# A change to a kernel

A Trainium2 kernel in raw Bass. Each change is traced through the code before it is run; then its result is given, and at the end why.

## The inputs

From the reference program:

~~~python
D_MODEL = 1024
BATCH = 1
SEQ = 256
DEPTH = 2
RET_HEADS = 4
RET_HEAD_DIM = D_MODEL // 8
D_RET = RET_HEADS * RET_HEAD_DIM
RET_CHUNK = 128
ROPE_BASE = 10000.0
POOL_WINDOWS = (2, 4, 8, 16)
POOL_GROUPS = 4
POOL_GROUP_DIM = D_MODEL // 8
D_POOL = POOL_GROUPS * POOL_GROUP_DIM
POOL_OUT_GROUP_DIM = D_MODEL // POOL_GROUPS
D_CONV = D_MODEL // 2
CONV_WIDTH = 31
D_FF = 2816
N_BRANCHES = 3
EPS = 1e-6
D_IN = 4 * D_RET + D_POOL + 2 * D_CONV + N_BRANCHES * D_MODEL
kernel_name = "hybrid_retention_pool_conformer_macaron"
_drawn_inputs = setup_inputs
def setup_inputs(seed: int = 0) -> dict:
    key = jax.random.key(seed)
    ks = jax.random.split(key, 24)
    f32 = jnp.float32
    L, D = DEPTH, D_MODEL
    def nrm(k, shape, scale):
        return jax.random.normal(k, shape, f32) * scale
    def gain(k, shape):
        return 1.0 + 0.05 * jax.random.normal(k, shape, f32)
    return {
        "x": jax.random.normal(ks[0], (BATCH, SEQ, D), f32),
        "positions": jnp.broadcast_to(jnp.arange(SEQ, dtype=jnp.int32)[None, :], (BATCH, SEQ)),
        "norm_ffn1": gain(ks[1], (L, D)),
        "w_ffn1_in": nrm(ks[2], (L, D, 2 * D_FF), D ** -0.5),
        "w_ffn1_out": nrm(ks[3], (L, D_FF, D), D_FF ** -0.5),
        "norm_mix": gain(ks[4], (L, D)),
        "w_in": nrm(ks[5], (L, D, D_IN), D ** -0.5),
        "gate_bias": nrm(ks[6], (L, N_BRANCHES * D), 0.02),
        "w_ret_out": nrm(ks[7], (L, D_RET, D), D_RET ** -0.5),
        "w_pool": nrm(ks[8], (L, POOL_GROUPS, POOL_GROUP_DIM, POOL_OUT_GROUP_DIM), POOL_GROUP_DIM ** -0.5),
        "pool_scale": gain(ks[9], (L, D)),
        "conv_w": nrm(ks[10], (L, CONV_WIDTH, D_CONV), CONV_WIDTH ** -0.5),
        "conv_b": nrm(ks[11], (L, D_CONV), 0.02),
        "conv_ln_g": gain(ks[12], (L, D_CONV)),
        "conv_ln_b": nrm(ks[13], (L, D_CONV), 0.02),
        "w_conv_out": nrm(ks[14], (L, D_CONV, D), D_CONV ** -0.5),
        "w_out": nrm(ks[15], (L, D, D), D ** -0.5),
        "norm_ffn2": gain(ks[16], (L, D)),
        "w_ffn2_in": nrm(ks[17], (L, D, 2 * D_FF), D ** -0.5),
        "w_ffn2_out": nrm(ks[18], (L, D_FF, D), D_FF ** -0.5),
        "norm_final": gain(ks[19], (D,)),
    }
def setup_inputs(seed=0):
    import zlib
    import numpy as np
    out = dict(_drawn_inputs(seed))
    spreads = {}
    factors = {'gate_bias': 8.0, 'conv_b': 3.251, 'conv_ln_b': 7.02}
    for name, (base, spread) in spreads.items():
        noise = np.random.default_rng([zlib.crc32(name.encode()), seed]).standard_normal(out[name].shape)
        drawn = base * np.exp(spread * noise) if base else spread * noise
        out[name] = __import__('jax').numpy.asarray(drawn.astype(out[name].dtype))
    for name, factor in factors.items():
        out[name] = (out[name] * factor).astype(out[name].dtype)
    return out
~~~

## The kernel

This version passes the check below. Parts that the changes do not touch are left out, as marked.

~~~python
from contextlib import ExitStack
import concourse.bass as bass
import numpy as np
from concourse import mybir
ALU = mybir.AluOpType
ACT = mybir.ActivationFunctionType
F32 = mybir.dt.float32
F32R = mybir.dt.float32r
BF16 = mybir.dt.bfloat16
I32 = mybir.dt.int32
U8 = mybir.dt.uint8
U16 = mybir.dt.uint16
P = 128
L = 2
D = 1024
S = 256
T = S // P
KT = D // P
F = 2816
FT = F // P
FB = F // 256
HEADS, DH = 4, 128
GROUPS = 4
CH = 4
TAPS = 31
PAD = TAPS - 1
NB = 512
EPS = 1e-6
ROPE_BASE = 10000.0
WINDOWS = (2, 4, 8, 16)
OUT_CHUNKS = [list(range(4)), [4, 5]] + [list(range(k, k + 4)) for k in range(6, FT, 4)]
FFN_CHUNKS = FB + len(OUT_CHUNKS)
MIX = FFN_CHUNKS
(M_A, M_B, M_Q, M_K, M_V, M_G, M_P, M_GATE_POOL, _, M_POOL, M_GATE_RET, _, M_RET, M_GATE_CONV, _,
 M_CONV, M_OUT, _) = range(MIX, MIX + 18)
FFN2 = MIX + 18
CHUNKS = FFN2 + FFN_CHUNKS
HALVES = 2 * CHUNKS
ALL_HALVES = L * HALVES
HALF_AT = 2048
HALF = P * HALF_AT
STEP = S + NB
FIRST_SIZE = KT + KT * STEP
W_IN_BLOCK = {M_A: 5, M_B: 6, M_Q: 0, M_K: 1, M_V: 2, M_G: 3, M_P: 4, M_GATE_POOL: 9,
              M_GATE_POOL + 1: 10, M_GATE_RET: 7, M_GATE_RET + 1: 8, M_GATE_CONV: 11,
              M_GATE_CONV + 1: 12}
POOLED, RET, CONV = 0, 1, 2
GATE_OF = {POOLED: 1, RET: 0, CONV: 2}
M_GATE = [M_GATE_POOL, M_GATE_RET, M_GATE_CONV]
M_BRANCH = [M_POOL, M_RET, M_CONV]
RAWS = 7
HIGHS = 5
FIRST = 4
QUARTERS = 4 * FIRST
HALF_SIZE = dict.fromkeys(range(CHUNKS), 2048)
HALF_SIZE[FB + 1] = HALF_SIZE[FFN2 + FB + 1] = 1024
HALF_SIZE[M_POOL] = 512
IN_BANK = {g: g % 2 for g in range(FB)}
IN_BANK |= {FFN2 + b: b % 2 for b in range(FB)}
IN_BANK |= {g: (g - MIX) % 2 for g in range(MIX, M_POOL)}
IN_BANK |= {M_GATE_RET: 1, M_GATE_RET + 1: 0, M_GATE_CONV: 1, M_GATE_CONV + 1: 0}
def out_bank(n):
    return 1 - n
PAR_GAIN = {0: 0, 1: KT, 3: 2 * KT}
PAR_CONV_W = 3 * KT
PAR_CONV_B = PAR_CONV_W + CH * TAPS
PAR_LN_G = PAR_CONV_B + CH
PAR_LN_B = PAR_LN_G + CH
PARAMS = PAR_LN_B + CH
TWO_PI_PARTS = []
_rest = 2 * np.pi
for _ in range(3):
    _e = 2.0 ** (np.floor(np.log2(_rest)) - 7)
    TWO_PI_PARTS.append(float(np.floor(_rest / _e) * _e))
    _rest -= TWO_PI_PARTS[-1]
TWO_PI_PARTS.append(float(np.float32(_rest)))
ANGLES_READY = 1 + T + 2 + len(TWO_PI_PARTS) + 1
ROUND = 1.5 * 2.0 ** 23
PI_BELOW = 3.1415925
NORM_AT = {0: 0, 1: 1, 3: 2}
SEAM = {key: i for i, key in enumerate([(0, 1), (0, 3), (1, 0), (1, 1), (1, 3)])}
ADDS_BEFORE = {0: CHUNKS - 1, 1: MIX - 1, 3: FFN2 - 1}
def trunk(nc, x_in, positions, weights_in, gate_bias, pool_scale, norm_final, params, ident_in,
          inv_freq_in, decay_in, band_in, first_in, out):
    with ExitStack() as ctx:
        def sb(name, shape, dt=F32):
            return ctx.enter_context(nc.sbuf_tensor(name, shape, dt))
        def sem(name):
            return ctx.enter_context(nc.semaphore(name))
        x = sb("x", [P, T, D])
        operands_at = nc.sbuf_base
        xT_hi = sb("xT_hi", [P, KT, S], F32R)
        xT_lo = sb("xT_lo", [P, KT, S], F32R)
        sideT_hi = sb("sideT_hi", [P, 4, S], F32R)
        sideT_lo = sb("sideT_lo", [P, 4, S], F32R)
        squares = sb("squares", [P, D], BF16)
        ident = sb("ident", [P, P])[:]
        decay = sb("decay", [P, HEADS, S])
        band = sb("band", [P, GROUPS, S + P])
        par = sb("par", [P, L, PARAMS])
        scale_row = sb("scale_row", [P, D])
        cos = sb("cos", [P, T, DH // 2])
        sin = sb("sin", [P, T, 2, DH // 2])
        inv_freq = sb("inv_freq", [P, DH // 2])
        pos = sb("pos", [P, T], I32)
        posf = sb("posf", [P, T])
        small = sb("small", [P, 8])
        meansq = sb("meansq", [P, T])
        meansq_eps = sb("meansq_eps", [P, T])
        rs = sb("rs", [P, T])
        half_rs = sb("half_rs", [P, T])
        end_small = sb("end_small", [P, 7, T])
        end_meansq = end_small[:, 0:3, :]
        end_eps, end_part, end_total, end_rs = (end_small[:, i, :] for i in range(3, 7))
        head_sumsq = sb("head_sumsq", [P, T, HEADS])
        head_meansq = sb("head_meansq", [P, T, HEADS])
        head_meansq_eps = sb("head_meansq_eps", [P, T, HEADS])
        head_rs = sb("head_rs", [P, T, HEADS])
        ln_stats = sb("ln_stats", [P, T, 6])
        ln_mean_var = sb("ln_mean_var", [P, T, 2])
        ln_small = sb("ln_small", [P, 3, T])
        ln_var, ln_rstd, ln_shift = (ln_small[:, i, :] for i in range(3))
        arena_from = nc.sbuf_base
        ring_at = operands_at + -(-(arena_from - operands_at) // 256) * 256
        end = [ring_at]
# ... lines 126 to 153 left out
        ua = place("ua", [P, T, NB])
        ub = place("ub", [P, T, NB])
        qk = place("qk", [P, 2, T, NB])
        v = place("v", [P, T, NB])
        g_silu = place("g_silu", [P, T, NB])
        pin = place("pin", [P, T, NB])
# ... lines 160 to 181 left out
        acc = ctx.enter_context(nc.psum_tensor("acc", [P, T, 2, NB], F32))
        tr = ctx.enter_context(nc.psum_tensor("tr", [P, 2, NB], F32))
        ret = ctx.enter_context(nc.psum_tensor("ret", [P, T, NB], F32))
        x_landed = [sem(f"x_landed{t}") for t in range(T)]
        ident_landed = sem("ident_landed")
        par_landed = sem("par_landed")
        pos_landed = sem("pos_landed")
        tables_landed = sem("tables_landed")
        raw_landed = [sem(f"raw_landed{i}") for i in range(RAWS)]
        first_landed = [sem(f"first_landed{i}") for i in range(QUARTERS)]
        bias_landed = sem("bias_landed")
        scale_landed = sem("scale_landed")
        stored = sem("stored")
        hi_split = sem("hi_split")
        lo_split = sem("lo_split")
        first_hi = sem("first_hi")
        first_lo = sem("first_lo")
        first_x_hi = sem("first_x_hi")
        first_x_lo = sem("first_x_lo")
        pool_scaled = sem("pool_scaled")
        front_used = sem("front_used")
        mm_done = sem("mm_done")
        taken = [[sem(f"acc_taken{t}{b}") for b in (0, 1)] for t in range(T)]
        tr_full = sem("tr_full")
        tr_taken = [sem(f"tr_taken{b}") for b in (0, 1)]
        x_hi_ready = sem("x_hi_ready")
        x_lo_ready = sem("x_lo_ready")
        x_split = sem("x_split")
        x_turned = [sem(f"x_turned{c}") for c in (0, 1)]
        x_joined = sem("x_joined")
        hT_hi_ready = sem("hT_hi_ready")
        hT_lo_ready = sem("hT_lo_ready")
        h_split = sem("h_split")
        h_turned = sem("h_turned")
        h_whole = sem("h_whole")
        silu_ready = sem("silu_ready")
        meansq_ready = sem("meansq_ready")
        eps_added = sem("eps_added")
        rs_ready = sem("rs_ready")
        pow_done = sem("pow_done")
        u_ready = sem("u_ready")
        u_split = sem("u_split")
        u_turned = [sem(f"u_turned{t}") for t in range(T)]
        u_whole = sem("u_whole")
        pad_zero = sem("pad_zero")
        conv_step = sem("conv_step")
        rot_step = sem("rot_step")
        rot_ready = sem("rot_ready")
        qk_split = sem("qk_split")
        qk_turned = [sem(f"qk_turned{t}") for t in range(T)]
        qk_whole = sem("qk_whole")
        ret_split = sem("ret_split")
        ret_turned = [sem(f"ret_turned{t}") for t in range(T)]
        ret_whole = sem("ret_whole")
        ret_lo_ready = sem("ret_lo_ready")
        inner_done = sem("inner_done")
        head_sumsq_ready = sem("head_sumsq_ready")
        head_meansq_ready = sem("head_meansq_ready")
        head_eps_added = sem("head_eps_added")
        head_rs_ready = sem("head_rs_ready")
        ret_ready = sem("ret_ready")
        side_hi_ready = sem("side_hi_ready")
        conv_lo_ready = sem("conv_lo_ready")
        yn_split = sem("yn_split")
        yn_turned = [sem(f"yn_turned{t}") for t in range(T)]
        yn_joined = sem("yn_joined")
        conv_active = sem("conv_active")
        gate_ready = sem("gate_ready")
        merged_ret = sem("merged_ret")
        merged_all = sem("merged_all")
        merged_split = sem("merged_split")
        merged_turned = [sem(f"merged_turned{c}") for c in (0, 1)]
        merged_joined = sem("merged_joined")
        merged_lo_ready = sem("merged_lo_ready")
        ln_stats_ready = sem("ln_stats_ready")
        ln_mean_ready = sem("ln_mean_ready")
        ln_var_ready = sem("ln_var_ready")
        ln_rstd_ready = sem("ln_rstd_ready")
        ln_shift_ready = sem("ln_shift_ready")
        constants_set = sem("constants_set")
        setup_dve = sem("setup_dve")
        setup_act = sem("setup_act")
        end_meansq_ready = sem("end_meansq_ready")
        end_summed = sem("end_summed")
        end_eps_added = sem("end_eps_added")
        end_totalled = sem("end_totalled")
        end_rs_ready = sem("end_rs_ready")
        end_weighted = sem("end_weighted")
        end_added = sem("end_added")
        end_parted = sem("end_parted")
        out_ready = [sem(f"out_ready{n}") for n in (0, 1)]
        PRODUCT = {}
        USE_OF_BANK = {}
        TURN = {}
        uses = [[0, 0] for _ in range(T)]
        def gain(l, norm, k):
            return par[:, l, PAR_GAIN[norm] + k:PAR_GAIN[norm] + k + 1]
        def piece(l, norm, t, c):
            return 4 * SEAM[l, norm] + 2 * t + c
        def moved(l, t, c):
            return 3 * l + 2 * t + c - 1
        def tokens(t):
            return slice(t * P, (t + 1) * P)
        def columns(n):
            return slice(n * NB, (n + 1) * NB)
        def bank(name):
            return tr[:, TURN[name] % 2, :]
        def first_x(k):
            return first[:, KT + k * STEP:KT + k * STEP + S]
        def first_weights(i):
            if i < KT:
                return first[:, KT + i * STEP + S:KT + (i + 1) * STEP]
            return raw[:, i // 4, columns(i % 4)]
        def first_gain(k):
            return first[:, k:k + 1]
        def splits(hf):
            return hf - FIRST + 1
        def loads(hf):
            return hf // RAWS + (hf % RAWS >= FIRST)
        def size(hf):
            return HALF_SIZE[hf // 2 % CHUNKS]
        def wait_half_used(e, hf):
            l, g, second = hf // HALVES, hf // 2 % CHUNKS, hf % 2
            if g == M_POOL:
                e.wait_ge(mm_done, PRODUCT[l, g, 1, second])
            elif second:
                e.wait_ge(mm_done, PRODUCT[l, g, 1, 1 if (l, g, 1, 1) in PRODUCT else 0])
            else:
                e.wait_ge(front_used, l * (CHUNKS - 1) + g + (g < M_POOL))
        def wait_product(e, l, g, t, n=0):
            e.wait_ge(mm_done, PRODUCT[l, g, t, n])
        def wait_acc_taken(e, l, g, t, n=0):
            b, before = USE_OF_BANK[l, g, t, n]
            e.wait_ge(taken[t][b], before + 1)
        def wait_tr_full(e, name):
            e.wait_ge(tr_full, TURN[name] + 1)
        def wait_tr_taken(e, name):
            e.wait_ge(tr_taken[TURN[name] % 2], TURN[name] // 2 + 1)
        def load_step(e, k):
            a, b = (KT + k * STEP if k else 0), KT + (k + 1) * STEP
            e.dma_start(first[:, a:b], first_in[P * a:P * b].rearrange("(p n) -> p n", p=P)
                        ).then_inc(first_landed[k], 16)
        block = ctx.enter_context(nc.Block())
        @block.tensor
        def _(pe):
            def done(mm, key):
                mm.then_inc(mm_done, 1)
                PRODUCT[key] = len(PRODUCT) + 1
            def wait_acc_free(l, g, t, n, b):
                before = uses[t][b]
                USE_OF_BANK[l, g, t, n] = b, before
                uses[t][b] += 1
                pe.wait_ge(taken[t][b], before)
            def wait_tr_free(name):
                k = len(TURN)
                TURN[name] = k
                pe.wait_ge(tr_taken[k % 2], k // 2)
            def product(o, lhs, rhs, first, last):
                (a_hi, a_lo), (b_hi, b_lo) = lhs, rhs
                nc.tensor.matmul(o, a_hi, b_hi, start=first, stop=False)
                nc.tensor.matmul(o, a_hi, b_lo, start=False, stop=False)
                return nc.tensor.matmul(o, a_lo, b_hi, start=False, stop=last)
            def weights(hf, a, n):
                s = slice(a, a + n)
                return w_hi[:, hf % HIGHS, s], w_lo[:, hf % RAWS, s]
            def xT(k, t):
                return xT_hi[:, k, tokens(t)], xT_lo[:, k, tokens(t)]
            def in_block(l, g, t, norm=None, mid={}):
                b = IN_BANK[g]
                wait_acc_free(l, g, t, 0, b)
                for k in range(KT):
# ... lines 353 to 357 left out
                    mm = product(acc[:, t, b, :], xT(k, t), weights(hf, k % 4 * NB, NB),
                                 k == 0, k == KT - 1)
                    if t == 1 and k == 3:
                        mm.then_inc(front_used, 1)
                    if k == KT - 1:
                        done(mm, (l, g, t, 0))
                    if k in mid:
                        mid[k]()
            def first_blocks():
                for g in (0, 1):
# ... lines 368 to 370 left out
                    for k in range(KT):
                        w_high, w_low = weights(2 * g + k // 4, k % 4 * NB, NB)
                        if g == k == 0:
                            pe.wait_ge(first_x_hi, 1)
                        pe.wait_ge(first_hi, KT * g + k + 1)
# ... lines 376 to 383 left out
                        pe.wait_ge(first_lo, KT * g + k + 1)
                        for t in range(T):
                            mm = nc.tensor.matmul(acc[:, t, b, :], xT_hi[:, k, tokens(t)], w_low,
                                                  start=False, stop=k == KT - 1)
                            if k == KT - 1:
                                done(mm, (0, g, t, 0))
                        if k == 3:
                            mm.then_inc(front_used, 1)
# ... lines 392 to 396 left out
            def wide(l, g, use, t, lhs, ks, first, last, mid={}):
                m = len(ks) // 2
                for n in (0, 1):
# ... lines 400 to 403 left out
                    for i, k in enumerate(ks):
# ... lines 405 to 407 left out
                        mm = product(acc[:, t, b, :], lhs(k, t),
                                     weights(hf, i % m * D + n * NB, NB),
                                     first and i == 0, closed and i == len(ks) - 1)
                        if t == 1 and n == 1 and i == m - 1:
                            mm.then_inc(front_used, 1)
                        if i == len(ks) - 1 and (last or t == n == 1):
                            done(mm, (l, g, t, n if last else 0))
                        if (n, i) in mid:
                            mid[n, i]()
            def transpose4(name, sources):
                wait_tr_free(name)
                for i, s in enumerate(sources):
                    mm = nc.tensor.transpose(bank(name)[:, i * P:(i + 1) * P], s, ident)
                mm.then_inc(tr_full, 1)
# ... lines 422 to 460 left out
            def last_products(l, g, ks):
                m = len(ks) // 2
                for i, k in enumerate(ks):
                    hf = l * HALVES + 2 * g + i // m
                    mm = product(acc[:, 1, out_bank(0), :], hT(k, 1), weights(hf, i % m * D, NB),
                                 False, i == len(ks) - 1)
                done(mm, (l, g, 1, 0))
                for part in (0, 1):
                    for i, k in enumerate(ks):
                        hf = l * HALVES + 2 * g + i // m
                        mm = product(ret[:, part, 0:256], hT(k, 1),
                                     weights(hf, i % m * D + NB + part * 256, 256),
                                     i == 0, i == len(ks) - 1)
                    done(mm, (l, g, 1, 1 + part))
            def side(k, t):
                return sideT_hi[:, k, tokens(t)], sideT_lo[:, k, tokens(t)]
            def pooled(l, i):
# ... lines 478 to 483 left out
                for c in (0, 1):
# ... lines 485 to 488 left out
                    nc.tensor.matmul(o[:, P:S], pin[:, 1, s], band[:, grp, S:S + P],
                                     start=True, stop=True)
                    mm = nc.tensor.matmul(o[:, 0:reach], pin[:, 0, s], band[:, grp, 0:reach],
                                          start=False, stop=True, skip_group_check=True)
                mm.then_inc(tr_full, 1)
            def scores(l, hd):
                name = ("scores", l, hd)
                pe.wait_ge(qk_whole, (l + 1) * 2 * T)
                wait_tr_free(name)
                nc.tensor.matmul(bank(name)[:, 0:S], qkT[:, 1, hd, 0:P], qkT[:, 0, hd, :],
                                 start=True, stop=True)
                nc.tensor.matmul(bank(name)[:, S:S + P], qkT[:, 1, hd, P:S], qkT[:, 0, hd, P:S],
                                 start=True, stop=True).then_inc(tr_full, 1)
            def inner(l, hd):
                wait_tr_taken(pe, ("scores", l, hd))
                for t in range(T):
                    wait_acc_taken(pe, l, M_V, t)
                s = slice(hd * P, (hd + 1) * P)
                nc.tensor.matmul(ret[:, 0, s], st[:, hd % 2, 0:P], v[:, 0, s],
                                 start=True, stop=True)
                nc.tensor.matmul(ret[:, 1, s], st[:, hd % 2, P:S], v[:, 0, s],
                                 start=True, stop=False)
                nc.tensor.matmul(ret[:, 1, s], st[:, hd % 2, S:S + P], v[:, 1, s],
                                 start=False, stop=True).then_inc(inner_done, 1)
            def pool_product(l):
                for t in range(T):
                    for n in (0, 1):
                        b = out_bank(n)
                        hf = l * HALVES + 2 * M_POOL + n
                        wait_acc_free(l, M_POOL, t, n, b)
                        if t == 0:
                            pe.wait_ge(lo_split, splits(hf))
                        wait_tr_taken(pe, ("pooled", l, n))
                        for grp in (2 * n, 2 * n + 1):
                            c = (grp - 2 * n) * 256
                            mm = product(acc[:, t, b, c:c + 256], side(grp, t),
                                         weights(hf, c, 256), True, True)
                        done(mm, (l, M_POOL, t, n))
            def mixer(l):
                two_blocks(l, M_A, 1)
                in_block(l, M_Q, 0)
                in_block(l, M_Q, 1)
                in_block(l, M_K, 0)
                in_block(l, M_K, 1)
                in_block(l, M_V, 0)
                in_block(l, M_V, 1)
                in_block(l, M_G, 0)
                in_block(l, M_G, 1)
                in_block(l, M_P, 0)
                in_block(l, M_P, 1, mid={3: lambda: scores(l, 0), 5: lambda: scores(l, 1)})
                in_block(l, M_GATE_POOL, 0, mid={3: lambda: inner(l, 0), 4: lambda: inner(l, 1),
                                                 5: lambda: pooled(l, 0),
                                                 7: lambda: pooled(l, 1)})
                in_block(l, M_GATE_POOL, 1, mid={3: lambda: scores(l, 2), 5: lambda: scores(l, 3)})
                in_block(l, M_GATE_POOL + 1, 0, mid={3: lambda: inner(l, 2),
                                                     5: lambda: inner(l, 3)})
                in_block(l, M_GATE_POOL + 1, 1)
                pool_product(l)
                in_block(l, M_GATE_RET, 0)
                in_block(l, M_GATE_RET, 1)
                in_block(l, M_GATE_RET + 1, 0)
                in_block(l, M_GATE_RET + 1, 1)
                for t in range(T):
                    pe.wait_ge(ret_lo_ready, l * T + t + 1)
                    wide(l, M_RET, M_RET, t, side, range(4), True, True)
                in_block(l, M_GATE_CONV, 0)
                in_block(l, M_GATE_CONV, 1, mid={4: lambda: turn_y(l, 0), 5: lambda: turn_y(l, 1)})
                in_block(l, M_GATE_CONV + 1, 0)
                in_block(l, M_GATE_CONV + 1, 1)
                pe.wait_ge(conv_lo_ready, l * T + 1)
                wide(l, M_CONV, M_CONV, 0, side, range(4), True, True)
                pe.wait_ge(conv_lo_ready, l * T + 2)
                wide(l, M_CONV, M_CONV, 1, side, range(4), True, True,
                     {(0, 1): lambda: turn_merged(l)})
                wait_tr_taken(pe, ("m", l))
                wide(l, M_OUT, M_OUT, 0, xT, range(4), True, False)
                pe.wait_ge(merged_lo_ready, moved(l, 0, 1) + 1)
                wide(l, M_OUT + 1, M_OUT, 0, xT, range(4, 8), False, True)
                for c in (0, 1):
                    pe.wait_ge(merged_lo_ready, moved(l, 1, c) + 1)
                    wide(l, M_OUT + c, M_OUT, 1, xT, range(4 * c, 4 * c + 4), c == 0, c == 1)
            def keep_busy(n):
                one = nc.const_aps.tensor(1.0, (P, 1), BF16)
                for _ in range(n):
                    nc.tensor.matmul(ret[:, 0, :], one.broadcast_to([P, P]),
                                     one.broadcast_to([P, NB]), start=True, stop=True)
            keep_busy(9)
            for l in range(L):
                ffn(l, 0, (l, 1))
                mixer(l)
                ffn(l, 1, (l + 1, 0) if l + 1 < L else None)
        @block.sync
        def _(sp):
            def turn_h(l, f, b):
                at = (2 * l + f) * FB + b
                sp.wait_ge(h_split, T * (at + 1))
                sp.wait_ge(h_whole, at)
                sp.dma_start_transpose(hT_planes[:].rearrange("p a (g n) -> p (a g) n", n=P),
                                       h_planes[:].rearrange("p a k t n -> p (a k t n)")
                                       ).then_inc(h_turned, 16)
            def turn_x(l, norm, t, c):
                at = piece(l, norm, t, c)
                sp.wait_ge(x_split, at + 1)
                if at > 1:
                    sp.wait_ge(x_joined, at - 1)
                sp.dma_start_transpose(xT_planes[c][:].rearrange("p a (g n) -> p (a g) n", n=P),
                                       x_planes[c].rearrange("p a k n -> p (a k n)")
                                       ).then_inc(x_turned[c], 16)
            def turn_u(l, t):
                sp.wait_ge(u_split, l * T + t + 1)
                sp.dma_start_transpose(qkT_planes[:, t].rearrange("p a h n -> p (a h) n"),
                                       qk_planes[:, t].rearrange("p a h n -> p (a h n)")
                                       ).then_inc(u_turned[t], 16)
            def turn_qk(l, i, t):
                at = 2 * T * l + T * i + t
                sp.wait_ge(qk_split, at + 1)
                if at >= T:
                    sp.wait_ge(qk_whole, at - T + 1)
                sp.dma_start_transpose(qkT_planes[:, t].rearrange("p a h n -> p (a h) n"),
                                       qk_planes[:, t].rearrange("p a h n -> p (a h n)")
                                       ).then_inc(qk_turned[t], 16)
            def turn_merged(l, t, c):
                sp.wait_ge(merged_split, moved(l, t, c) + 1)
                if t == c == 1:
                    sp.wait_ge(merged_joined, moved(l, 0, 1) + 1)
                sp.dma_start_transpose(retT_planes[:, c].rearrange("p a h n -> p (a h) n"),
                                       ret_planes[:, c].rearrange("p a h n -> p (a h n)")
                                       ).then_inc(merged_turned[c], 16)
            def turn_yn(l, t):
                sp.wait_ge(yn_split, l * T + t + 1)
                sp.dma_start_transpose(retT_planes[:, t].rearrange("p a h n -> p (a h) n"),
                                       ret_planes[:, t].rearrange("p a h n -> p (a h n)")
                                       ).then_inc(yn_turned[t], 16)
            def turn_ret(l, t):
                sp.wait_ge(ret_split, l * T + t + 1)
                sp.dma_start_transpose(retT_planes[:, t].rearrange("p a h n -> p (a h) n"),
                                       ret_planes[:, t].rearrange("p a h n -> p (a h n)")
# ... lines 626 to 632 stand in the diff
                sp.dma_start(raw[:, i // 4, s], half_in(i // 4)[:, s]
                             ).then_inc(first_landed[i], 16)
            def load_x(t):
                sp.dma_start(x[:, t, :], x_in.rearrange("a (t p) d -> p (a t) d", p=P)[:, t, :]
                             ).then_inc(x_landed[t], 16)
            load_x(0)
            for hf in range(FIRST, ALL_HALVES):
                if hf == FIRST + 2:
                    load_x(1)
                if hf >= RAWS:
                    wait_half_used(sp, hf - RAWS)
                n = size(hf)
                sp.dma_start(raw[:, hf % RAWS, 0:n], half_in(hf)[:, 0:n]
                             ).then_inc(raw_landed[hf % RAWS], 16)
                if hf % HALVES == 2 * FFN2:
                    turn_merged(hf // HALVES, 0, 1)
                    turn_merged(hf // HALVES, 1, 0)
                if hf % HALVES == 2 * FFN2 + 1:
                    turn_merged(hf // HALVES, 1, 1)
                for at, norm in ((0, 0), (MIX, 1), (FFN2, 3)):
                    if (hf // HALVES, norm) in SEAM:
                        for ahead, t, c in ((2, 0, 0), (2, 0, 1), (3, 1, 0), (3, 1, 1)):
                            if hf % HALVES == 2 * at + ahead:
                                turn_x(hf // HALVES, norm, t, c)
                l, g = hf // HALVES, (hf % HALVES - RAWS - 1) // 2
                for f in (0, 1):
                    if hf % 2 == 0 and f * FFN2 <= g < f * FFN2 + FB:
                        turn_h(l, f, g - f * FFN2)
                for t in range(T):
                    if hf % HALVES == 2 * M_B + t + RAWS:
                        turn_u(l, t)
                    if hf % HALVES == 2 * M_K + RAWS:
                        turn_qk(l, 0, t)
                    if hf % HALVES == 2 * M_V + RAWS:
                        turn_qk(l, 1, t)
                    if hf % HALVES == 2 * M_POOL + 1 + RAWS:
                        turn_ret(l, t)
                    if hf % HALVES == 2 * M_GATE_CONV + 1 + RAWS:
                        turn_yn(l, t)
            for t in range(T):
                sp.wait_ge(out_ready[1], t + 1)
                sp.dma_start(out.rearrange("a (t p) d -> p (a t) d", p=P)[:, t, columns(1)],
                             weighted[:, t, columns(1)]).then_inc(stored, 16)
            sp.wait_ge(stored, 16 * 2 * T)
# ... lines 677 to 682 stand in the diff
                n = size(hf)
                act.wait_ge(raw_landed[hf % RAWS], 16 * loads(hf))
                if hf // 2 % CHUNKS == M_POOL:
                    act.wait_ge(pool_scaled, 2 * (hf // HALVES) + hf % 2 + 1)
                if hf >= HIGHS:
                    wait_half_used(act, hf - HIGHS)
                nc.scalar.copy(w_hi[:, hf % HIGHS, 0:n], raw[:, hf % RAWS, 0:n]
                               ).then_inc(hi_split, 1)
            def cast_first(i):
                hf, s = i // 4, columns(i % 4)
                act.wait_ge(first_landed[i], 16)
                nc.scalar.copy(w_hi[:, hf, s], first_weights(i)).then_inc(first_hi, 1)
            def first_x_high(k):
                act.wait_ge(first_landed[k], 16)
                nc.scalar.activation(xT_hi[:, k, :], first_x(k), ACT.Copy, scale=first_gain(k)
                                     ).then_inc(x_hi_ready, 1)
            def wait_x(l, norm, t, c):
                if l == 0 and norm == 0:
                    act.wait_ge(x_landed[t], 16)
                elif norm == 0:
                    wait_acc_taken(act, l - 1, FFN2 + FB, t, c)
                else:
                    wait_acc_taken(act, l, FB if norm == 1 else M_OUT, t, c)
            def split_x(l, norm, t, c):
                wait_x(l, norm, t, c)
                act.wait_ge(x_turned[c], 16 * (piece(l, norm, t, c) // 2))
                nc.scalar.copy(x_planes[c],
                               x[:, t, columns(c)].bitcast(U16)
                               .rearrange("p (k n a) -> p a k n", k=4, a=2)).then_inc(x_split, 1)
            def x_high(l, norm, t, c):
                act.wait_ge(x_joined, piece(l, norm, t, c) + 1)
                for i in range(4):
                    k = 4 * c + i
                    nc.scalar.activation(xT_hi[:, k, tokens(t)], x_whole[:, i, :],
                                         ACT.Copy, scale=gain(l, norm, k)
                                         ).then_inc(x_hi_ready, 1)
            def square(l, norm, t):
                for c in (0, 1):
                    wait_x(l, norm, t, c)
                at = l * 6 + 2 * NORM_AT[norm] + t
                if at:
                    act.wait_ge(meansq_ready, at)
                nc.scalar.activation(squares[:], x[:, t, :], ACT.Square, scale=D ** -0.5,
                                     accum_out=meansq[:, t:t + 1]).then_inc(meansq_ready, 1)
            def split_h(l, f, b, t):
                at = (2 * l + f) * FB + b
                wait_acc_taken(act, l, f * FFN2 + b, t)
                act.wait_ge(h_turned, 16 * at)
                nc.scalar.copy(h_planes[:, :, :, t, :],
                               h[:, t, :].bitcast(U16).rearrange("p (k n a) -> p a k n", k=2, a=2)
                               ).then_inc(h_split, 1)
            def h_high(l, f, b):
                act.wait_ge(h_whole, (2 * l + f) * FB + b + 1)
                nc.scalar.copy(hT_hi[:, 2 * b:2 * b + 2, :], hT_whole[:]).then_inc(hT_hi_ready, 1)
            def silu(l, f, b, t):
                g = f * FFN2 + b
                if b == 0:
                    act.wait_ge(rs_ready, l * 6 + 4 * f + t + 1)
                else:
                    wait_acc_taken(act, l, g - 1, t)
                wait_product(act, l, g, t)
                nc.scalar.activation(silu_gate[:, t, :], acc[:, t, IN_BANK[g], 0:256],
                                     ACT.Silu, scale=rs[:, t:t + 1]).then_inc(silu_ready, 1)
            def seam(l, norm, hf):
                split_x(l, norm, 0, 0)
                split_x(l, norm, 0, 1)
                square(l, norm, 0)
                x_high(l, norm, 0, 0)
                cast(hf + 1)
                cast(hf + 2)
                x_high(l, norm, 0, 1)
                split_x(l, norm, 1, 0)
                split_x(l, norm, 1, 1)
                cast(hf + 3)
                x_high(l, norm, 1, 0)
                square(l, norm, 1)
                x_high(l, norm, 1, 1)
                cast(hf + 4)
            def ffn(l, f, after):
                g0 = f * FFN2
# ... lines 763 to 866 left out
            def head_squares(l, t):
                act.wait_ge(inner_done, l * HEADS + HEADS)
                for hd in range(HEADS):
                    s = slice(hd * P, (hd + 1) * P)
                    nc.scalar.activation(squares[:, t * NB + hd * P:t * NB + (hd + 1) * P],
                                         ret[:, t, s], ACT.Square,
# ... lines 873 to 1014 left out
            for k in range(1, KT):
                first_x_high(k)
                cast_first(k)
            for i in range(KT, QUARTERS):
# ... lines 1019 to 1049 left out
            last_square(1, slice(NB, NB + 256), 1)
            store(1)
        @block.vector
        def _(dve):
# ... lines 1054 to 1069 left out
            def first_x_low(k):
                if k == 0:
                    dve.wait_ge(first_landed[k], 16)
# ... lines 1073 to 1222 left out
            def rotary(l, i, t):
                g = (M_Q, M_K)[i]
                a = acc[:, t, IN_BANK[g], :].rearrange("p (h s n) -> p h s n", h=HEADS, s=2)
                r = rot[:].rearrange("p a n -> p (a n)")[:, 0:NB]
# ... lines 1227 to 1230 left out
                cs = cos[:, t:t + 1, :].broadcast_to([P, 2 * HEADS, DH // 2])
# ... lines 1232 to 1236 left out
                for s in (0, 1):
                    sn = sin[:, t, s:s + 1, :].broadcast_to([P, HEADS, DH // 2])
# ... lines 1239 to 1266 left out
            def scale_pool(l, n):
# ... lines 1268 to 1270 left out
                nc.vector.tensor_tensor(raw[:, hf % RAWS, 0:NB], raw[:, hf % RAWS, 0:NB],
# ... lines 1272 to 1307 left out
            def retained(l, t):
                dve.wait_ge(head_rs_ready, l + 1)
                for hd in range(HEADS):
                    s = slice(hd * P, (hd + 1) * P)
                    a = nc.vector.scalar_tensor_tensor(ua[:, t, s], ret[:, t, s],
# ... lines 1313 to 1485 left out
            for k in range(KT):
                first_x_low(k)
                sub_first(k)
            for i in range(KT, QUARTERS):
# ... lines 1490 to 1523 left out
            for part in (0, 1):
                s = slice(NB + part * 256, NB + part * 256 + 256)
                dve.wait_ge(end_added, part + 1)
                add_last(ret[:, part, 0:256], s, (L - 1, CHUNKS - 1, 1, 1 + part))
# ... lines 1528 to 1534 left out
        def _(pool):
# ... lines 1536 to 1548 left out
            def load_bias(l, br):
                row = GATE_OF[br] * D
                pool.dma_start(bias[:],
                               gate_bias.rearrange("l (o n) -> l o n", o=1)[l, :, row:row + D]
                               .broadcast_to([P, D])).then_inc(bias_landed, 16)
# ... lines 1554 to 1557 left out
            def mixer(l):
# ... lines 1559 to 1564 left out
                pool.dma_start(scale_row[:], pool_scale.rearrange("l (o n) -> l o n", o=1)[l]
                               .broadcast_to([P, D])).then_inc(scale_landed, 16)
# ... lines 1567 to 1570 left out
                nc.gpsimd.tensor_tensor(flat[1], flat[0], small[:, 3:4].broadcast_to([P, 8]),
                                        ALU.mult).then_inc(head_meansq_ready, 1)
                pool.wait_ge(head_meansq_ready, l + 1)
                nc.gpsimd.tensor_tensor(flat[2], flat[1], small[:, 1:2].broadcast_to([P, 8]),
                                        ALU.add).then_inc(head_eps_added, 1)
                pool.wait_ge(head_eps_added, l + 1)
                nc.gpsimd.tensor_tensor(flat[3], flat[2], small[:, 0:1].broadcast_to([P, 8]),
# ... lines 1578 to 1583 left out
                nc.gpsimd.tensor_tensor(ln_rstd, ln_var, small[:, 0:1].broadcast_to([P, T]),
# ... lines 1585 to 1599 left out
            pool.dma_start(bias[:], norm_final.rearrange("(o n) -> o n", o=1).broadcast_to([P, D])
# ... lines 1601 to 1633 left out
def inv_freq_table():
    half = DH // 2
    f = np.float32(ROPE_BASE) ** (-np.arange(half, dtype=np.float32) / np.float32(half))
    return np.ascontiguousarray(np.broadcast_to(f.astype(np.float32), (P, half)))
def in_order_of_use(w):
# ... lines 1639 to 1644 left out
    for g0, n in ((0, "1"), (FFN2, "2")):
        w_i = w[f"w_ffn{n}_in"].reshape(L, KT, P, 2, FB, 256)
        w_o = w[f"w_ffn{n}_out"].reshape(L, FT, P, D)
        for b in range(FB):
            put(g0 + b, w_i[:, :, :, :, b].reshape(L, KT, P, NB))
        for i, ks in enumerate(OUT_CHUNKS):
            put(g0 + FB + i, w_o[:, ks[0]:ks[-1] + 1])
    for g, c in W_IN_BLOCK.items():
        put(g, w["w_in"].reshape(L, KT, P, -1, NB)[:, :, :, c])
# ... lines 1654 to 1656 left out
    for i in (0, 1):
        put(M_OUT + i, w["w_out"].reshape(L, KT, P, D)[:, 4 * i:4 * i + 4])
    return stream.reshape(-1)
def kernel(**inputs):
# ... lines 1661 to 1679 left out
    by_features = arrays["x"][0].T.reshape(KT, P, S)
    w_first = arrays["weights"][:2 * HALF].reshape(2, P, 4, NB).transpose(0, 2, 1, 3)
    steps = np.concatenate([by_features, w_first.reshape(KT, P, NB)], axis=2)
# ... lines 1683 to 1692 left out
~~~

## The check

Each version is built for the chip and then run in the instruction-level simulator with its race detector on. The run must end, and the outputs must be finite and agree with the reference within bounds. A version can fail by a data race, a semaphore race, a deadlock, NaN or inf, wrong values, a read of memory that it has not written, or a refusal by the build. The simulator fills memory that was never written with NaN and refuses most reads of bytes that still belong to an earlier tile. The race detector takes semaphore waits and drains, with what follows from them, as order. Queue order serves between TensorE's matmuls and transposes, except in the row-tile case below; on another engine it does not order a compute instruction's write after an earlier compute instruction's read, whatever the distance. It also counts as data races, when nothing orders them, two engines on one PSUM bank and 32-partition quadrant, reads included; two matmuls from different row tiles of one tiling mode into one bank and quadrant; and two Pool instructions in which different Q7 cores both read or both write the same 16 partitions, the cores being counted from each operand's start partition. A wait on an engine's compute instruction covers its earlier compute instructions. Most reads of SBUF or PSUM bytes last written under another tensor's name are refused, padding included.

## Change 1, to the kernel above

~~~diff
--- before.py
+++ after.py
@@ -626,7 +626,7 @@
                                        ).then_inc(ret_turned[t], 16)
             def half_in(hf):
                 return weights_in[hf * HALF:(hf + 1) * HALF].rearrange("(p n) -> p n", p=P)
-            for k in range(KT):
+            for k in (0, 1, 3, 4, 5, 6, 7):
                 load_step(sp, k)
             for i in range(KT, QUARTERS):
                 s = columns(i % 4)
@@ -677,6 +677,8 @@
         @block.scalar
         def _(act):
             nc.scalar.preload_act_table_set("silu_and_others")
+            act.wait_ge(first_landed[0], 1)
+            load_step(act, 2)
             def cast(hf):
                 if hf >= ALL_HALVES:
                     return
~~~

### Trace

1. The diff, hunk by hunk.
 - Hunk 1 (SP): `for k in range(KT)` becomes `for k in (0, 1, 3, 4, 5, 6, 7)`. SP drops its DMA into step 2 of `first`, and with it the increment of `first_landed[2]`.
 - Hunk 2 (ScalarE): after the table preload, it adds `act.wait_ge(first_landed[0], 1)` and `load_step(act, 2)`. These touch `first_landed[0]` (wait), `first` step 2 (write) and `first_landed[2]` (+16).

2. Is every step still loaded exactly once? KT = D // P = 8. SP's tuple has seven entries: 0, 1, 3, 4, 5, 6, 7. ScalarE adds 2. Each `first_landed[k]` with k < 8 still gets one `.then_inc(first_landed[k], 16)`. The loop over `range(KT, QUARTERS)` is untouched and feeds indices 8 to 15. No wait on 16 loses its increment.

3. Which bytes does the moved DMA write? STEP = S + NB = 768.
 - k = 0: columns 0 to 776.
 - k = 1: a = 8 + 768 = 776, b = 1544.
 - k = 2: a = 8 + 1536 = 1544, b = 2312.
 - k = 3: starts at 2312.
 - k = 7: a = 5384, b = 6152 = FIRST_SIZE.

 The ranges abut without overlap, so the ScalarE-issued DMA writes none of the bytes SP's DMAs write. The DRAM source `first_in[P * a:P * b]` is only read.

4. Is the DMA legal from ScalarE? `load_step(e, k)` issues `e.dma_start`, with the same operands for either engine. The Trainium skill's DMA page calls plain copies from SP or ACT both HWDGE, so moving the issuer changes no rule on dtype or shape. `load_step` is defined before the Block and is in scope. The destination is 128 partitions with a contiguous 768-element row, which is far below the descriptor limit. No space is added.

5. Can the new wait hang? SP's first load is `load_step(sp, 0)`. The printed hunk context shows only `half_in` defined between the turn functions and the loop, with no SP wait ahead of the load. That DMA needs nothing from ScalarE, so `first_landed[0]` reaches 16 and passes 1. ScalarE then continues. SP's later waits for ScalarE products come after both loads, so no cycle forms.

6. Is the wait on 1 a fault? The Trainium skill's DMA page warns that only the full 16 means that all data landed; an intermediate value says nothing about which bytes did. So any reader relying on this wait could read stale data.
 - What follows directly is `load_step(act, 2)`, which reads `first_in` and writes columns 1544 to 2312. It reads nothing that step 0 wrote, so the wait only paces the issue.
 - The readers of landed bytes keep their own waits: `cast_first(i)` has `act.wait_ge(first_landed[i], 16)`, `first_x_high(k)` has `act.wait_ge(first_landed[k], 16)`, and DVE at k = 0 has `dve.wait_ge(first_landed[k], 16)`.

7. Could different increments meet that wait? In the printed code `first_landed[0]` is incremented by one DMA alone: `load_step` at k = 0. The quarter loop starts at index 8. There is no second instruction whose increment could stand in, and no clear is printed. What remains is that one DMA's sixteen partial counts can each satisfy 1. They belong to the same instruction, but a detector counting them separately could object. This is a residual doubt.

8. Does a reader of step 2 lean on SP's order?
 - ScalarE at k = 2 runs `first_x_high(2)` and `cast_first(2)`, each behind `first_landed[2]` at 16.
 - `first_gain(2)` is column 2, inside step 0. ScalarE's step-0 handling precedes the `range(1, KT)` loop in lines left out, so its wait on `first_landed[0]` at 16 is not shown. That dependency is not moved by this change: step 0 stays first on SP, and the new wait adds only a partial order.
 - DVE's `first_x_low(2)` and `sub_first(2)` have bodies left out; nothing printed ties them to SP issue order.

9. Neighbours on ScalarE. The preload before the DMA touches no step-2 bytes. SP transposes come much later, and the DMA page says a transpose next to ordinary DMAs needs nothing. Overwriting `first` later follows its readers, which follow `first_landed[2]` as before.

10. Weighing. No data hazard, lost increment or hang appears. The riskiest new access is the ScalarE-issued write of `first` columns 1544 to 2312, closed by `act.wait_ge(first_landed[i], 16)` in `cast_first` and the like wait in `first_x_high`. The partial-count wait could be reported as a semaphore race; that is the main alternative. The forecast is a pass.

Verdict before the run: it passes the check (chance of passing: 73 in 100).

### Result

The version failed with a semaphore race.

~~~text
SemaphoreRace: Activation (I-6281) waits for semaphore $113 first_landed0 >= 1, which can be met part-way through SP (I-5600) (incremented it to 16): on hardware the wait may pass before all of it has landed.
~~~

## Trying a fix

Step 7 found this fault and left it as a residual doubt: Activation (I-6281) is the added `act.wait_ge(first_landed[0], 1)`, and SP (I-5600) is `load_step(sp, 0)`, whose one increment of 16 lands in parts. The wait has to ask for the whole 16.

~~~diff
--- before.py
+++ after.py
@@ -678,5 +678,5 @@
         def _(act):
             nc.scalar.preload_act_table_set("silu_and_others")
-            act.wait_ge(first_landed[0], 1)
+            act.wait_ge(first_landed[0], 16)
             load_step(act, 2)
             def cast(hf):
~~~

At 16 the wait passes only once the single DMA of step 0 has landed in full, so no part of its increment can meet it. Nothing else printed increments `first_landed[0]`, and `load_step(sp, 0)` waits for nothing of ScalarE, so no deadlock should follow. ScalarE still issues step 2, and its readers keep their waits for 16. A small risk stays in left-out lines that might have leaned on SP as the issuer. Chance of passing: 95 in 100.

The patched version passed the check.

The run confirms that a threshold of 16 removes the race and that the check then passes without a deadlock; it was not run on a chip. The patch cures the fault and keeps step 2 issued from ScalarE. It gives up the early issue: `load_step(act, 2)` no longer overlaps the landing of step 0. No other printed wait on `first_landed` asks for less than 16.

## Why change 1 failed

The rule comes from the message and the Trainium skill's DMA page: the engines that a DMA uses finish independently, each adds 1, and only the full 16 means that all its data has landed. It needs no second incrementing instruction. Before the change, SP issued step 2 in its own loop with no such wait.

On a chip the early pass looks harmless: `load_step(act, 2)` reads `first_in` and writes columns 1544 to 2312, which step 0 does not fill. The printed waits on `first_landed[0]` that guard data ask for 16. `first_gain(k)` at k above 0 also reads step 0, behind a wait that likely lies in lines left out. Only the checker objects (not run on a chip).

The trace in hindsight. Step 7 went wrong. It asked whether "different increments" could meet the wait, found one incrementing instruction, and left the sixteen partial counts as a "residual doubt" because "they belong to the same instruction". It leaned, without checking, toward increments within one DMA not counting as different.

Step 6 had already cited the DMA page's warning, but dismissed it because no data read relied on the wait. That answers a data race; a semaphore race concerns the wait itself. The same page's rule to wait for multiples of 16, set beside `act.wait_ge(first_landed[0], 1)` and `.then_inc(first_landed[k], 16)`, showed the fault before the run.

Step 10 then ranked the right fault as the alternative and forecast a pass. The byte ranges in step 3 recount correctly, and step 6's view that `load_step(act, 2)` reads nothing of step 0 stands. Its list of waits is incomplete: `first_x_high(k)` waits for `first_landed[k]`, yet its `first_gain(k)` lies in step 0, which step 8 noticed. The patched version changes the threshold alone, and it passed.

To carry over. When a change adds a wait on a DMA's semaphore or alters its threshold, check that the threshold falls where a whole increment ends, here at a multiple of 16; a value inside an increment can be met part-way through it and reported as a semaphore race even if the wait only paces an issue and guards no data.
